# A change to a kernel

A Trainium2 kernel in raw Bass. Each change is traced through the code before it is run; then its result is given, and at the end why.

## The inputs

From the reference program:

~~~python
D_MODEL = 1024
BATCH = 1
SEQ = 512
DEPTH = 1
LRU_WIDTH = D_MODEL * 5 // 4
LRU_HEADS = 10
LRU_HEAD_DIM = LRU_WIDTH // LRU_HEADS
LRU_C = 8.0
LRU_CONV = 4
POOL_WIDTH = D_MODEL
POOL_WINDOWS = (2, 4, 8, 16)
POOL_GROUPS = len(POOL_WINDOWS)
POOL_GROUP_DIM = POOL_WIDTH // POOL_GROUPS
N_BRANCHES = 2
IN_WIDTH = LRU_WIDTH + POOL_WIDTH + N_BRANCHES * D_MODEL
D_FF = D_MODEL * 11 // 4
FFN_CONV = 3
RMS_EPS = 1e-6
SSM_WIDTH = 512
SSM_GROUP = 16
SSM_GROUPS = SSM_WIDTH // SSM_GROUP
SSM_STATE = 64
ATT_HEADS = 8
ATT_HEAD_DIM = 64
ATT_WIDTH = ATT_HEADS * ATT_HEAD_DIM
KV_LATENT = 128
IDX_HEADS = 4
IDX_HEAD_DIM = 64
TOPK_MAX = 256
Q_BLOCK = 128
FFN_HIDDEN = ((-(-8 * D_MODEL // 3) + 255) // 256) * 256
IN_SIZES = (SSM_WIDTH, ATT_WIDTH, KV_LATENT, IDX_HEADS * IDX_HEAD_DIM, IDX_HEAD_DIM, IDX_HEADS, D_MODEL, D_MODEL)
D_IN = sum(IN_SIZES)
EPS = 1e-6
_drawn_inputs = setup_inputs
def setup_inputs(seed=0):
    out = dict(first_inputs(seed))
    for name, value in second_inputs(seed + 1).items():
        if name != "x":
            out[name + "_2"] = value
    return out
def setup_inputs(seed=0):
    import zlib
    import numpy as np
    out = dict(_drawn_inputs(seed))
    spreads = {}
    factors = {'b_gate': 8.0,
     'ba_f': 8.0,
     'bx_f': 8.0,
     'ba_b': 8.0,
     'bx_b': 8.0,
     'b_pool': 8.0,
     'conv_f_b': 7.528,
     'b_mod_2': 5.779,
     'norm1_g_2': 8.0,
     'ssm_a_re_2': 64.0,
     'ssm_a_im_2': 64.0,
     'ssm_log_dt_2': 64.0,
     'ssm_b_re_2': 64.0,
     'ssm_b_im_2': 64.0,
     'ssm_c_re_2': 64.0,
     'ssm_c_im_2': 64.0,
     'b_ssm_glu_2': 46.898,
     'kv_norm_g_2': 8.0,
     'idx_k_norm_g_2': 8.0,
     'norm2_g_2': 3.892}
    for name, (base, spread) in spreads.items():
        noise = np.random.default_rng([zlib.crc32(name.encode()), seed]).standard_normal(out[name].shape)
        drawn = base * np.exp(spread * noise) if base else spread * noise
        out[name] = jnp.asarray(drawn.astype(out[name].dtype))
    for name, factor in factors.items():
        out[name] = (out[name] * factor).astype(out[name].dtype)
    return out
~~~

## The kernel

This version passes the check below. Parts that the changes do not touch are left out, as marked.

~~~python
from contextlib import ExitStack
import numpy as np
import concourse.bass as bass
from concourse import mybir
F32 = mybir.dt.float32
F32R = mybir.dt.float32r
ALU = mybir.AluOpType
ACT = mybir.ActivationFunctionType
S = 512
UB = 8
NRAW = 4
NHI = 4
NLO = 4
NBLK = 1976
NUNIT = NBLK // UB
EPS = 1e-6
# ... lines 17 to 61 left out
assert not _work and _ga == 7
FIRST_IN = [("w_in", 0), ("w_in", 10), ("w_in", 1), ("w_in", 11)]
# ... lines 64 to 69 stand in the diff
    return ("mb", u % NMB) if u < 24 else ("mc", (u - 24) % NMC)
ORDER = (
# ... lines 72 to 75 left out
ROOTS = [1, 2, 3, "ki", "ck", 5, 6]
class Book:
    def __init__(self):
        self.events, self.gone, self.home, self.before, self.real = {}, {}, {}, {}, False
    def note(self, name, event):
        if self.real:
            assert self.events[name] == event, name
        else:
            assert name not in self.events, name
            self.events[name] = event
# ... lines 86 to 88 left out
    def at(self, *name):
        return self.events[name] if self.real else self.events.get(name, (None, 0))
    def freed(self, *name):
        most = {}
        for b in self.before[name]:
            for sem, n in self.gone[b] if self.real else self.gone.get(b, ()):
                if n > most.get(id(sem), (sem, 0))[1]:
                    most[id(sem)] = (sem, n)
        return list(most.values())
class Sig:
    def __init__(self, book, sem, by=1):
        self.book, self.sem, self.by, self.n = book, sem, by, 0
    def tick(self, name=None, *freed):
        self.n += self.by
        if name:
            self.book.note(name, (self.sem, self.n))
        self.release(*freed)
        return self.sem, self.by
    def note(self, *name):
        self.book.note(name, (self.sem, self.n))
# ... lines 109 to 111 left out
    def now(self):
        return self.sem, self.n
class Eng:
    def __init__(self, eng):
        self.eng, self.seen = eng, {}
    def wait_ge(self, *events):
        for sem, value in events:
            if value > self.seen.get(id(sem), 0):
                self.seen[id(sem)] = value
                self.eng.wait_ge(sem, value)
class Counting:
    def done(self, *args, **kw):
        return self
    then_inc = wait_ge = matmul = transpose = activation = preload_act_table = dma_start = done
# ... lines 126 to 133 stand in the diff
            if b % UB == 0:
                out += self.ahead(b)
        self.blocks += n
        return out
    def ahead(self, b=None):
        last = min((self.blocks if b is None else b) // UB + self.depth, NUNIT)
        out = list(range(self.next, last))
        self.next = max(self.next, last)
        return out
class Kit:
    def __init__(self, nc, top, x_d, w_d, mod_d, cond_d, vec_d, cst_d, inv_d, ssm_d, uk_d, spill_d,
# ... lines 145 to 153 left out
        self.at, self.freed = book.at, book.freed
# ... lines 155 to 159 left out
        self.pe_done, self.act_done = sig("pe_done"), sig("act_done")
        self.dve_done, self.pool_done = sig("dve_done"), sig("pool_done")
        self.w_hi, self.w_neg = sig("w_hi"), sig("w_neg")
        self.w_lo = [sig(f"w_lo{i}", 16) for i in range(NLO)]
# ... lines 164 to 175 left out
        def sb(name, shape, dt=F32):
            return top.enter_context(nc.sbuf_tensor(name, shape, dt))
        self.banks = [top.enter_context(nc.psum_tensor(f"ps{i}", [128, S], F32))[:, :]
                      for i in range(NBANK)]
        self.raw = sb("raw", [128, NRAW, UB * 128])
        self.whi = sb("whi", [128, NHI, UB * 128], F32R)
        self.wlo = sb("wlo", [128, NLO, UB * 128], F32R)
# ... lines 183 to 185 left out
        self.ident, self.ones, self.tri = (self.cst[:, i, :] for i in range(3))
        self.base = (nc.sbuf_base + 31) // 32 * 32
        self.slots = (nc.sbuf_usable_end - self.base) // (4 * S)
        self.made = {}
        self.bank = {}
    def vc(self, name, j=0, n=1):
        return self.vec[:, VOFF[name] + j:VOFF[name] + j + n]
    def sm(self, name, j=0, n=1):
        return self.sml[:, SOFF[name] + j:SOFF[name] + j + n]
    def place(self, i, n):
        if (i, n) not in self.made:
            self.made[i, n] = [self.nc.alloc_sbuf_tensor_at(
                f"pl_{k}{i}_{n}", [128, n * S], t, offset=self.base + 4 * S * i)[:, :]
                for k, t in (("f", F32), ("r", F32R))]
        return self.made[i, n]
    def sb(self, *name):
        return self.place(*self.book.home[name])[0]
    def sr(self, *name):
# ... lines 204 to 209 stand in the diff
    def put(name, i, n, old):
        assert name not in home, name
        home[name] = (i, n)
        before[name] = [o for o in dict.fromkeys(old) if o is not None]
    def take(*name):
        i, old = free.pop(0)
        put(name, i, 1, [old])
# ... lines 217 to 225 left out
    def give(*name):
        i, n = home[name]
        free.extend((i + j, name) for j in range(n))
# ... lines 229 to 234 left out
    def squares(n, m, keep=0):
        take("sq", n, m)
        if m != keep:
# ... lines 238 to 245 stand in the diff
            take("nf", n, m)
            give("nf", n, m)
    for m in range(8):
        take("x0", m)
# ... lines 250 to 252 left out
    rows(1)
    normed(1, "h1")
# ... lines 255 to 347 left out
    for m in range(8):
        squares("g", m)
        squares(3, m)
        next(consts, None)
# ... lines 352 to 356 left out
    for j in range(22):
        give_pair("act1", j)
# ... lines 359 to 366 stand in the diff
    def s5():
        def outputs(s):
# ... lines 369 to 392 left out
    def dsa():
# ... lines 394 to 397 left out
        take("sq", "ki", 0)
        yield
# ... lines 400 to 408 stand in the diff
        run([("pt",)], 4)
        for t in (3, 2, 1):
# ... lines 411 to 415 left out
            for rnd in (2, 5, 8, 11, 14):
                if t == 3 and rnd == 2:
                    take("ck")
                    take("sq", "ck", 0)
# ... lines 420 to 428 stand in the diff
            for n in ("scr", "wk", "e1"):
                give(n, t)
# ... lines 431 to 503 left out
    rows(5)
    normed(5, "h5")
    for j in range(22):
        take("f2", j)
        pair("act2", j)
        give("f2", j)
        if j == 11:
            for i in range(NMC):
                give("mc", i)
# ... lines 513 to 521 stand in the diff
    free = [(i, None) for i in range(NBANK)]
    ready = set()
    k.plan.clear()
    def take(*tile):
        i, old = free.pop(0)
        k.bank[tile] = i
        k.book.before[tile] = [old] if old else []
        T.wait_ge(*k.freed(*tile))
        return k.banks[i]
    def give(*tile):
        free.append((k.bank[tile], tile))
    def block(tile, kk, pair, out, start, stop):
# ... lines 534 to 536 left out
        wh, wl = k.whi[:, u % NHI, c], k.wlo[:, u % NLO, c]
        if j == 0:
            T.wait_ge(at("w_hi", u), at("w_lo", u))
        T.wait_ge(at(pair, kk, "hi"))
        matmul(out, wh, sr(pair, kk, "hi"), start=start, stop=False)
        matmul(out, wl, sr(pair, kk, "hi"), start=False, stop=False)
        T.wait_ge(at(pair, kk, "lo"))
        mm = matmul(out, wh, sr(pair, kk, "lo"), start=False, stop=stop)
        if stop or j == UB - 1:
# ... lines 546 to 556 stand in the diff
        outs = []
        for kk in range(8):
            for n, t in enumerate(tiles):
                if kk == 0:
                    outs.append(take(*t))
                block(t, kk, pair, outs[n], kk == 0, kk == 7)
# ... lines 563 to 588 stand in the diff
        if kind == "ga":
            tile("w_in", 18 + i, range(8), "h1")
        elif kind == "pool":
            tile("w_in", 10 + i, range(8), "h1")
        elif kind == "lru_in":
            tile("w_in", i, range(8), "h1")
# ... lines 595 to 603 left out
        else:
            tile("w_in", 26 + i, range(8), "h1")
            tile("p_b", i, range(8), "yb")
    done.release(*[("yb", t, h) for t in range(8) for h in ("hi", "lo")])
    for m in range(8):
        if m == 7:
            tile("w_in", 25, range(8), "h1")
        tile("p_a", m, range(10), "hs")
# ... lines 612 to 620 stand in the diff
        tile("w_up", j, range(8), "h2")
        tile("w_up", 22 + j, range(8), "h2")
    done.release(*[("h2", i, h) for i in range(8) for h in ("hi", "lo")])
    def turn_b(c):
        b = take("s5_turn", c)
        T.wait_ge(at("s5_b"))
        for j in range(4):
            mm = transpose(b[:, 128 * j:128 * j + 128],
                           k.ssm[:, c, 4 * j:4 * j + 4, :].rearrange("p s n -> p (s n)"), k.ident)
# ... lines 630 to 641 stand in the diff
    def s5():
        def outputs(s):
            j, i = divmod(s, 4)
            rows = slice(32 * i, 32 * i + 32)
# ... lines 646 to 648 left out
            T.wait_ge(at("z_re", s), at("z_im", s))
            matmul(y[rows], k.ssm[:, 2, s, :], sb("q1", s), start=True, stop=False,
# ... lines 651 to 657 left out
        for s in range(16):
            j, i = divmod(s, 4)
            rows = slice(32 * i, 32 * i + 32)
            for c in range(2):
                b = take("bu", c, s)
                T.wait_ge(at("xs", j), at("s5_bt", 1))
# ... lines 664 to 675 left out
    def dsa():
# ... lines 677 to 682 left out
        T.wait_ge(at("kw"))
        for t in range(4):
            mm = transpose(b[:, 128 * t:128 * t + 128], sb("kw")[:, 128 * t:128 * t + 128], k.ident)
# ... lines 686 to 692 stand in the diff
        yield
        yield
        for t in (3, 2, 1):
            kmax = 128 * (t + 1)
            for hh in range(4):
                rows = slice(64 * (hh % 2), 64 * (hh % 2) + 64)
                b = take("rel_ps", t, hh)
                T.wait_ge(at("qi", hh // 2), at("ki"), at("ki_2"))
                matmul(b[:, 0:kmax], sb("qi", hh // 2)[rows, 128 * t:128 * t + 128],
                       sb("kw")[rows, 0:kmax], start=True, stop=True).then_inc(
                    *done.tick(("rel_ps", t, hh)))
                give("rel_ps", t, hh)
            for rnd in (2, 5, 8, 11, 14):
# ... lines 706 to 712 stand in the diff
                elif t == 3 and rnd == 8:
                    b = take("ck_turn")
                    T.wait_ge(at("ck"))
                    for q in range(4):
                        mm = transpose(b[:, 128 * q:128 * q + 128],
                                       sb("ck")[:, 128 * q:128 * q + 128], k.ident)
                    mm.then_inc(*done.tick(("ck_turn",)))
# ... lines 720 to 725 left out
        def latent(hh):
            rows = slice(64 * (hh % 2), 64 * (hh % 2) + 64)
            b = take("ql_ps", hh)
            T.wait_ge(at("qt", hh // 2), at("uk"))
            matmul(b, k.uk[rows, 0, 128 * (hh // 2):128 * (hh // 2) + 128],
                   sb("qt", hh // 2)[rows], start=True, stop=True).then_inc(
                *done.tick(("ql_ps", hh), *([("qt", hh // 2)] if hh % 2 else [])))
            give("ql_ps", hh)
        def scores(hh):
            for t in (3, 2, 1, 0):
                b = take("sc", hh, t)
                T.wait_ge(at("ql", hh), at("ck"))
                matmul(b[:, 0:128 * (t + 1)], sb("ql", hh)[:, 128 * t:128 * t + 128],
                       sb("ck")[:, 0:128 * (t + 1)], start=True, stop=True).then_inc(
# ... lines 740 to 747 left out
        for hh in range(8):
            rows = slice(64 * (hh % 2), 64 * (hh % 2) + 64)
# ... lines 750 to 753 left out
            for t in (3, 2, 1, 0):
                b = take("p_turn", hh, t)
                T.wait_ge(at("p", hh, t))
                for q in range(t + 1):
                    mm = transpose(b[:, 128 * q:128 * q + 128],
# ... lines 759 to 764 left out
            for q in range(4):
                mm = matmul(b[:, 128 * q:S], sb("nat")[:, 128 * q:128 * q + 128],
# ... lines 767 to 802 left out
    for c in ORDER:
        next(steps[c], None)
    done.release(*[("ys", i, h) for i in range(4) for h in ("hi", "lo")])
    for m in range(8):
# ... lines 807 to 815 stand in the diff
        tile("w_ffn_gate_2", j, range(8), "h5")
# ... lines 817 to 845 stand in the diff
        A.wait_ge(at(*made), *freed("sq", n, m))
        act(sb("sq", n, m), src, ACT.Square, scale=scale).then_inc(*done.tick(("sq", n, m)))
    def root(n, width):
        A.wait_ge(at("sums", n))
        act(sm("r", 4 * ROOTS.index(n), 4), ps("sums", n)[:, 0:4], ACT.Sqrt, bias=EPS,
            scale=1.0 / width).then_inc(*done.tick(("root", n), ("sums", n)))
    def rounded(pair, m, src, made):
# ... lines 853 to 859 stand in the diff
                act(sr(pair, m, "hi"), sb("nf", n, m), ACT.Identity, bias=shift(m)).then_inc(
                    *done.tick((pair, m, "hi")))
# ... lines 862 to 877 stand in the diff
        A.wait_ge(at("w_in", 18 + m), *freed("ga", m))
        act(sb("ga", m), ps("w_in", 18 + m), ACT.Sigmoid, bias=vc("b_gate", m)).then_inc(
            *done.tick(("ga", m), ("w_in", 18 + m)))
    for kind, i in MIX:
        if kind == "ga":
            gate_a(i)
        elif kind == "pool":
# ... lines 885 to 888 left out
            act(sb("pl", i)[:, w // 2:w // 2 + S], ps("w_in", 10 + i), ACT.Copy).then_inc(
                *done.tick(("pl_in", i), ("w_in", 10 + i)))
        elif kind == "lru_in":
# ... lines 892 to 894 left out
            act(sb("xa", i), ps("w_in", i), ACT.Identity, bias=vc("conv_a_b", i),
                scale=vc("conv_a_w", 20 + i)).then_inc(*done.tick(("xa_tap", i)))
        elif kind == "lru":
            weights(4)
            for t, d, w, b in (("rr", 0, "wa_f", "ba_f"), ("rr", 1, "wa_b", "ba_b"),
                               ("ii", 0, "wx_f", "bx_f"), ("ii", 1, "wx_b", "bx_b")):
                A.wait_ge(at(w, i), *freed(t, d, i))
                act(sb(t, d, i), ps(w, i), ACT.Sigmoid, bias=vc(b, i)).then_inc(
                    *done.tick((t, d, i), (w, i)))
            for d in range(2):
                A.wait_ge(at("rr", d, i), at("lam"), *freed("th", d, i))
                act(sb("th", d, i), sb("rr", d, i), ACT.Tanh,
                    scale=sm("half8", 10 * d + i)).then_inc(*done.tick(("th", d, i)))
            for d in range(2):
                A.wait_ge(at("th", d, i))
                act(sb("rr", d, i), sb("rr", d, i), ACT.Exp,
                    scale=sm("neg8", 10 * d + i)).then_inc(*done.tick(("decay", d, i)))
# ... lines 912 to 951 left out
    def up(j):
# ... lines 953 to 955 left out
        act(sb("up", j), ps("w_up", j), ACT.Identity, bias=vc("conv_f_b", j),
            scale=vc("conv_f_w", 44 + j)).then_inc(*done.tick(("up_tap", j)))
# ... lines 958 to 964 left out
        up(22 + j)
# ... lines 966 to 982 stand in the diff
        act(sb("xs", j), ps("w_in_2", j), ACT.Copy).then_inc(
# ... lines 984 to 1001 left out
    def proj(tile, w, scale=1.0, made=None):
        weights(8)
        A.wait_ge(at("w_in_2", w), *freed(*tile))
        act(sb(*tile), ps("w_in_2", w), ACT.Copy, scale=scale).then_inc(
            *done.tick(made or tile, ("w_in_2", w)))
    def dsa():
        proj(("qi", 0), 9, 0.125)
        proj(("qi", 1), 10, 0.125)
# ... lines 1010 to 1016 stand in the diff
            ps("kw_turn").rearrange("p (t n) -> p t n", t=4)[:, :, 64:68], ACT.Copy,
            scale=0.5).then_inc(*done.tick(("wi",), ("kw_turn",)))
        yield
        root("ki", 64)
# ... lines 1021 to 1023 left out
        A.wait_ge(at("ki"), at("wi"), at("kw_turn"))
        A.eng.dma_start(sb("kw")[64:128], sb("kw")[0:64]).then_inc(*k.ki_in.tick(("ki_2",)))
        yield
        for t in (3, 2, 1):
# ... lines 1028 to 1032 left out
                    *done.tick(("relu", t, hh), ("rel_ps", t, hh)))
            for rnd in (2, 5, 8, 11, 14):
# ... lines 1035 to 1041 stand in the diff
                    yield
                elif t == 3 and rnd == 8:
                    A.wait_ge(at("ck_turn"), *freed("nat"))
                    act(sb("nat"), ps("ck_turn"), ACT.Copy).then_inc(
# ... lines 1046 to 1050 left out
        def latent(hh):
            A.wait_ge(at("ql_ps", hh), *freed("ql", hh))
            act(sb("ql", hh), ps("ql_ps", hh), ACT.Copy).then_inc(
                *done.tick(("ql", hh), ("ql_ps", hh)))
        def scores(hh):
            for t in (3, 2, 1, 0):
                kmax = 128 * (t + 1)
                A.wait_ge(at("p_max", hh, t))
                act(sb("fs", hh, t)[:, 0:kmax], sb("fs", hh, t)[:, 0:kmax], ACT.Exp,
                    bias=sm("nm", 4 * (hh % 2) + t),
# ... lines 1061 to 1099 left out
    def glu():
        for m in range(8):
# ... lines 1102 to 1107 left out
            act(sb("side", m), ps("w_ssm_glu_2", 8 + m), ACT.Sigmoid,
                bias=vc("b_ssm_glu_2", 8 + m)).then_inc(
# ... lines 1110 to 1120 left out
        rounded("mg2", m, sb("side", m), ("merge2", m))
    for m in range(8):
        weights(8)
        square(5, m, sb("xw", m), ("x", 5, m), last=m == 7)
    root(5, 1024)
    normed(5, "h5", lambda m: sm("mod", 24 + m))
    for j in range(22):
# ... lines 1128 to 1133 left out
            weights(8)
        rounded("act2", j, sb("f2", j), ("f2", j))
# ... lines 1136 to 1142 stand in the diff
def vector_engine(k, V):
    at, sb, sr, ps, freed, vc, sm, done = k.at, k.sb, k.sr, k.ps, k.freed, k.vc, k.sm, k.dve_done
# ... lines 1145 to 1163 stand in the diff
        V.wait_ge(at(pair, m, "hi"), *freed(pair, m, "lo"))
        tt(sr(pair, m, "lo"), src, sr(pair, m, "hi").bitcast(F32), ALU.subtract).then_inc(
            *done.tick((pair, m, "lo"), *freed_by))
    def halves(pair, m, src, *freed_by):
        V.wait_ge(done.now(), *freed(pair, m, "hi"))
        copy(sr(pair, m, "hi"), src).then_inc(*done.tick((pair, m, "hi")))
        rest(pair, m, src, *freed_by)
    def normed(n, pair, xname, made, gain, shift=None):
        for m in range(8):
            V.wait_ge(at("rows", n), at(*made, m), *freed("nf", n, m))
            stt(sb("nf", n, m), sb(xname, m), gain(m), ps("rows", n), ALU.mult,
                ALU.mult).then_inc(*done.tick(("nf", n, m), *([("rows", n)] if m == 7 else [])))
            if shift:
                V.wait_ge(at(pair, m, "hi"), *freed(pair, m, "lo"))
                stt(sr(pair, m, "lo"), sb("nf", n, m), shift(m), sr(pair, m, "hi").bitcast(F32),
                    ALU.add, ALU.subtract).then_inc(*done.tick((pair, m, "lo"), ("nf", n, m)))
# ... lines 1180 to 1190 stand in the diff
    V.wait_ge(done.now())
    tt(t0, t0, lam, ALU.min).then_inc(*done.tick(("lam_min",)))
    normed(1, "h1", "x0", ("x0",), lambda m: vc("g_mix", m))
    done.release(*[("x0", m) for m in range(8)])
    V.wait_ge(at("lam_exp"))
    ts(t2, t1, 2.0, None, ALU.add).then_inc(*done.tick())
    V.wait_ge(done.now())
    reciprocal(t2, t2).then_inc(*done.tick())
# ... lines 1199 to 1204 left out
    for q in (17, 15, 13, 11, 9, 7, 5, 3, 1):
# ... lines 1206 to 1208 left out
        ts(t3, t3, 1.0 / q, None, ALU.add).then_inc(*done.tick())
# ... lines 1210 to 1212 left out
    ts(t2, lam, -1.0, 0.0, ALU.mult, ALU.max).then_inc(*done.tick())
# ... lines 1214 to 1216 left out
    ts(sm("half8", 0, 20), t3, 4.0, None, ALU.mult).then_inc(*done.tick())
    ts(sm("neg8", 0, 20), t3, -8.0, None, ALU.mult).then_inc(*done.tick(("lam",)))
# ... lines 1219 to 1292 left out
    def constants():
        are, aim = vc("ssm_a_re_2", 0, 16), vc("ssm_a_im_2", 0, 16)
        dt, ang, kk, rr, lre, lim, den, ta, tb, cre, cim, mag = (
# ... lines 1296 to 1402 left out
    def mod_step(n=1):
        nonlocal steps
        for u in range(steps, steps + n):
# ... lines 1406 to 1408 left out
            last = 19 <= u < 24 or u >= 38
# ... lines 1410 to 1414 left out
    def mod_bias(first, n):
        V.wait_ge(at("mod_used", first + n - 1))
        tt(sm("mod", first, n), sm("mod", first, n), vc("b_mod_2", first, n), ALU.add).then_inc(
            *done.tick(("mod_cols", first)))
    consts = constants()
    for m in range(8):
# ... lines 1421 to 1426 left out
        next(consts)
        if m > 2:
            mod_step()
    for m in range(8):
        V.wait_ge(at("w_out", m), at("x", 1, m))
        tt(sb("x", m), sb("x", m), ps("w_out", m), ALU.add).then_inc(
            *done.tick(("x", 2, m), ("w_out", m)))
        add_square(2, m)
# ... lines 1435 to 1441 stand in the diff
        f, b = sb("up", j), ps("w_up", j)
        V.wait_ge(at("up_tap", j))
        stt(f[:, 1:S], b[:, 0:S - 1], vc("conv_f_w", j), f[:, 1:S], ALU.mult, ALU.add).then_inc(
            *done.tick())
        V.wait_ge(done.now())
        stt(f[:, 0:S - 1], b[:, 1:S], vc("conv_f_w", 88 + j), f[:, 0:S - 1], ALU.mult,
# ... lines 1448 to 1453 left out
    for j in range(22):
# ... lines 1455 to 1460 left out
        if j == 11:
# ... lines 1462 to 1467 left out
            tt(sm("gs1", 0, 8), sm("gs1", 0, 8), vc("g_final", 0, 8), ALU.mult).then_inc(
# ... lines 1469 to 1472 left out
    def s5_matrices():
# ... lines 1474 to 1483 left out
        tt(bre, bre, t2v, ALU.subtract).then_inc(*done.tick())
        tt(bim, bim, tv, ALU.add).then_inc(*done.tick())
        ts(k.ssm[:, 3], k.ssm[:, 3], -1.0, None, ALU.mult).then_inc(
            *done.tick(("s5_b",), ("sq5", 0), ("sq5", 1), ("ssm",)))
    for m in range(8):
        V.wait_ge(at("w_down", m), at("x_back", m))
# ... lines 1490 to 1513 stand in the diff
            ALU.mult).then_inc(*done.tick(("x", 4, m), *([("rows", "g")] if m == 7 else [])))
    def s5():
        def outputs(s):
            if s % 4 == 3:
                j = s // 4
                V.wait_ge(at("s5_y", j), at("xs", j))
                stt(sb("xs", j), sb("xs", j), vc("ssm_d_2", j), ps("s5_y", j), ALU.mult,
# ... lines 1521 to 1555 left out
    def dsa():
        yield
        yield
# ... lines 1559 to 1565 stand in the diff
            ALU.mult, ALU.mult).then_inc(*done.tick(("ki",), ("rows", "ki")))
        yield
# ... lines 1568 to 1570 left out
        ts(masks[:, 0:128], k.tri, 3.3e-9, None, ALU.mult).then_inc(*done.tick(("mask", 0)))
        for t in (3, 2, 1):
            kmax = 128 * (t + 1)
            scr, wk, e1 = (sb(n, t)[:, 0:kmax] for n in ("scr", "wk", "e1"))
            for hh in range(4):
                w = sm("wi", 4 * t + hh)
                V.wait_ge(at("relu", t, hh), at("wi"))
                if hh == 0:
                    ts(scr, scr, w, None, ALU.mult).then_inc(*done.tick())
# ... lines 1580 to 1588 left out
            for rnd in range(16):
# ... lines 1590 to 1594 left out
                    cur = wk
                if rnd in (2, 5, 8, 11, 14):
# ... lines 1597 to 1603 stand in the diff
                            ALU.mult).then_inc(*done.tick(("ck",), ("rows", "ck")))
# ... lines 1605 to 1608 left out
            ts(mk, scr, thr, None, ALU.is_gt, ALU.add, accum_out=need).then_inc(*done.tick())
            counted = done.now()
            ts(e1, scr, thr, None, ALU.is_equal).then_inc(*done.tick())
            equal = done.now()
            V.wait_ge(counted)
            ts(need, need, -1.0, 128.0, ALU.mult, ALU.add).then_inc(*done.tick())
# ... lines 1615 to 1622 left out
            ts(mk, mk, -1.0, BIG, ALU.add, ALU.mult).then_inc(
# ... lines 1624 to 1683 left out
    def gated_add(col, m, w, old, new, n):
        V.wait_ge(at(w, m), at("x", old, m))
        stt(sb("xw", m), ps(w, m), sm("mod", col + m), sb("xw", m), ALU.mult, ALU.add).then_inc(
# ... lines 1687 to 1689 left out
    for m in range(8):
        gated_add(16, m, "w_out_2", 4, 5, 5)
        if m < 6:
            mod_step(2)
        if m == 6:
            mod_bias(24, 16)
            V.wait_ge(at("mod_cols", 24))
# ... lines 1697 to 1703 stand in the diff
        V.wait_ge(at("silu", j), at("w_ffn_up_2", j))
        tt(sb("f2", j), ps("w_ffn_up_2", j), sb("f2", j), ALU.mult).then_inc(
            *done.tick(("f2", j), ("w_ffn_up_2", j)))
        rest("act2", j, sb("f2", j), ("f2", j))
        if 4 <= j < 12:
            mod_step()
    mod_bias(40, 8)
    V.wait_ge(at("mod_cols", 40))
# ... lines 1712 to 1726 stand in the diff
            P.eng.dma_start(k.wlo[:, u % NLO, :].bitcast(F32), k.raw[:, u % NRAW, :],
                            accum_op=ALU.add).then_inc(*k.w_lo[u % NLO].tick(("w_lo", u)))
    def weights(n):
        halves(units.due(n))
    def normed():
        halves(units.ahead())
        weights(32)
# ... lines 1734 to 1739 stand in the diff
            weights(16)
# ... lines 1741 to 1751 left out
    def load_table(s):
        if s < 16:
            P.wait_ge(*([at("back_im", s - 3)] if s > 2 else freed("tbuf")), at("tab_out", s))
            P.eng.dma_start(sb("tbuf")[:, 2 * S * (s % 3):2 * S * (s % 3 + 1)],
                            k.tab_d[s]).then_inc(*k.tab_in[s % 3].tick(("tab", s)))
    def s5():
        def outputs(s):
            if s % 4 == 3:
                j = s // 4
                P.wait_ge(at("ys", j, "hi"), *freed("ys", j, "lo"))
                tt(sr("ys", j, "lo"), sb("xs", j), sr("ys", j, "hi").bitcast(F32),
                   ALU.subtract).then_inc(*done.tick(("ys", j, "lo"), ("xs", j)))
        for s in range(3):
            load_table(s)
        for s in range(16):
            q1, q2, q3, q4 = (sb(f"q{i}", s) for i in (1, 2, 3, 4))
            yield
            P.wait_ge(at("turn_re", s))
# ... lines 1770 to 1807 left out
    def glu():
        for m in range(8):
# ... lines 1810 to 1813 left out
            P.wait_ge(at("glu_out", m), at("sg", m))
# ... lines 1815 to 1819 left out
    for c in ORDER:
        if c == "g":
            left -= 1
        if c != "g" or left >= 0:
            next(steps[c], None)
# ... lines 1825 to 1830 stand in the diff
    units = Units(NRAW - 1)
    def load(u):
        if u < NUNIT:
            if u >= NRAW:
                Q.wait_ge(at("w_lo", u - NRAW), at("w_hi", u - NRAW))
            dma(k.raw[:, u % NRAW, :], k.w_d[u]).then_inc(*k.raw_in[u % NRAW].tick(("raw", u)))
    def weights(n):
        for u in units.due(n):
            load(u + NRAW)
    def normed():
        for u in units.ahead():
            load(u + NRAW)
        weights(32)
    for m in range(4, 8):
        dma(sb("x0", m), k.x_d[m]).then_inc(*k.x_in[m].tick(("x0", m)))
# ... lines 1846 to 1859 left out
    def load_mod(n=1):
        nonlocal loads
        for u in range(loads, loads + n):
            last = u - (NMB if u < 24 else NMC)
# ... lines 1864 to 1905 left out
        dma(sb("xw", m), k.xs_d[m]).then_inc(*k.x_in[m].tick(("x_back", m)))
# ... lines 1907 to 1979 left out
        dma(k.out_d[m], sb("xw", m)).then_inc(*k.y_out[0].tick(("y", m)))
# ... lines 1981 to 2006 left out
def lay_out(inputs, plan):
    f = {k: np.asarray(v) for k, v in inputs.items()}
    one = {k: v[0] for k, v in f.items() if k not in ("x", "g_final", "final_g_2", "c_2")}
    ki = np.zeros((1024, 3584), np.float32)
# ... lines 2011 to 2086 left out
~~~

## The check

Each version is built for the chip and then run in the instruction-level simulator with its race detector on. The run must end, and the outputs must be finite and agree with the reference within bounds. A version can fail by a data race, a semaphore race, a deadlock, NaN or inf, wrong values, a read of memory that it has not written, or a refusal by the build. The simulator fills memory that was never written with NaN and refuses most reads of bytes that still belong to an earlier tile.

## Change 1, to the kernel above

~~~diff
--- before.py
+++ after.py
@@ -64,6 +64,7 @@
 FIRST_UP = [("w_up", 0), ("w_up", 22), ("w_up", 1), ("w_up", 23)]
 FIRST_IN_2 = [("w_in_2", 0), ("w_in_2", 1), ("w_in_2", 2), ("w_in_2", 3)]
 FIRST_FFN_2 = [("w_ffn_gate_2", 0), ("w_ffn_up_2", 0), ("w_ffn_gate_2", 1), ("w_ffn_up_2", 1)]
+X_ORDER = (0, 4, 1, 5, 2, 6, 3, 7)
 UP_STEPS = tuple(int(j > 1 and j % 2 == 0) for j in range(22))
 NMB, NMC = 5, 10
 def mod_home(u):
@@ -126,8 +127,8 @@
     tensor_tensor = tensor_scalar = scalar_tensor_tensor = tensor_tensor_scan = tensor_copy = done
     reciprocal = memset = max = match_replace = tensor_tensor_reduce = done
 class Units:
-    def __init__(self, depth):
-        self.blocks, self.next, self.depth = 0, 0, depth
+    def __init__(self, depth, made=0):
+        self.blocks, self.next, self.depth = 0, made, depth
     def due(self, n):
         out = []
         for b in range(self.blocks, self.blocks + n):
@@ -204,6 +205,10 @@
         return self.place(*self.book.home[name])[1]
     def ps(self, *name):
         return self.banks[self.bank[name]]
+    def factor(self, n, t=0, cols=1):
+        if n == 3:
+            return self.sm("r2", t, cols)
+        return self.sm("r", 4 * ROOTS.index(3 if n == "g" else n) + t, cols)
 def layout(k):
     home, before = k.book.home, k.book.before
     free = [(i, None) for i in range(k.slots)]
@@ -238,8 +243,6 @@
             give("sq", n, m)
     def rows(n):
         give("sq", n, 0)
-        take("diag", n)
-        give("diag", n)
     def normed(n, pairs):
         run([(pairs, m, h) for m in range(8) for h in ("hi", "lo")], 16)
         for m in range(8):
@@ -359,8 +362,6 @@
     give("sq", "g", 0)
     rows(3)
     normed(3, "u")
-    take("diag", "g")
-    give("diag", "g")
     for j in range(4):
         take("xs", j)
     run([("tbuf",)], 6)
@@ -400,9 +401,7 @@
         yield
         give("sq", "ki", 0)
         yield
-        take("diag", "ki")
-        yield
-        give("diag", "ki")
+        yield
         yield
         yield
         run([("masks",)], 3)
@@ -420,9 +419,7 @@
                 if t == 3 and rnd == 5:
                     give("sq", "ck", 0)
                     yield
-                    take("diag", "ck")
                     yield
-                    give("diag", "ck")
                 if t == 3 and rnd == 8:
                     take("nat")
                 yield
@@ -513,9 +510,12 @@
             give("cond", 1)
     for m in range(8):
         give_pair("h5", m)
+    for m in range(2):
+        take("xg", m)
     for m in range(8):
         squares(6, m)
     rows(6)
+    take("row", 6)
 def tensor_engine(k, T):
     at, sb, sr, done = k.at, k.sb, k.sr, k.pe_done
     matmul, transpose = T.eng.matmul, T.eng.transpose
@@ -546,11 +546,13 @@
             mm.then_inc(*done.tick(tile if stop else None))
         if j == UB - 1:
             done.note("unit", u)
-    def tile(w, m, ks, pair):
+    def tile(w, m, ks, pair, norms=()):
         if (w, m) in ready:
             return
         out = take(w, m)
         for kk in ks:
+            if norms and kk == ks[-1]:
+                sums(norms, 0)
             block((w, m), kk, pair, out, kk == ks[0], kk == ks[-1])
         give(w, m)
     def first(tiles, pair):
@@ -563,26 +565,40 @@
         for t in tiles:
             give(*t)
             ready.add(t)
-    def squares_sum(norms, rows=128):
-        b = take("sums", norms[0])
-        for n in norms:
-            T.wait_ge(at("sq_sum", n))
-        T.wait_ge(at("ones"))
+    def sums(norms, m, first=0, last=7):
+        if m == first:
+            take("sums", norms[0])
+        b = k.ps("sums", norms[0])
         for i, n in enumerate(norms):
+            T.wait_ge(at("sq", n, m) if m != 0 or last == first or n == 1 else at("sq_part", n))
             for t in range(4):
                 c = 4 * i + t
-                mm = matmul(b[:, c:c + 1], sb("sq", n, 0)[0:rows, 128 * t:128 * t + 128],
-                            k.ones[0:rows, 0:1], start=True, stop=True)
-        mm.then_inc(*done.tick(("sums", norms[0]), *[("sq", n, 0) for n in norms]))
-        give("sums", norms[0])
-    def to_rows(n):
-        b = take("rows", n)
-        T.wait_ge(at("diag", n))
-        matmul(b, k.ones, sb("diag", n), start=True, stop=True).then_inc(
-            *done.tick(("rows", n), ("diag", n)))
-        give("rows", n)
+                mm = matmul(b[:, c:c + 1], sb("sq", n, m)[:, 128 * t:128 * t + 128], k.ones[:, 0:1],
+                            start=m == first and c == 0, stop=m == last and c == 4 * len(norms) - 1)
+            mm.then_inc(*done.tick(None, ("sq", n, m)))
+        if m == last:
+            done.note("sums", norms[0])
+            give("sums", norms[0])
+    def sums_of(n, rows):
+        b = take("sums", n)
+        T.wait_ge(at("sq", n, 0))
+        for t in range(4):
+            mm = matmul(b[:, t:t + 1], sb("sq", n, 0)[0:rows, 128 * t:128 * t + 128],
+                        k.ones[0:rows, 0:1], start=True, stop=True)
+        mm.then_inc(*done.tick(("sums", n), ("sq", n, 0)))
+        give("sums", n)
+    def to_rows(n, copy=None):
+        b = take("rows", copy or n)
+        T.wait_ge(at("inv_rms2") if n == 3 else at("inv_rms", 3 if n == "g" else n))
+        for t in range(4):
+            mm = matmul(b[:, 128 * t:128 * t + 128],
+                        k.factor(n, t).broadcast_to([128, 128]), k.ident, start=True, stop=True)
+        mm.then_inc(*done.tick(("rows", copy or n)))
+        give("rows", copy or n)
+    T.wait_ge(at("ones"))
+    for m in X_ORDER:
+        sums([1], m, X_ORDER[0], X_ORDER[-1])
     T.wait_ge(at("ident"), at("tri"))
-    squares_sum([1])
     to_rows(1)
     first(FIRST_IN, "h1")
     for kind, i in MIX:
@@ -612,9 +628,9 @@
     done.release(*[("hs", i, h) for i in range(10) for h in ("hi", "lo")])
     done.release(*[("h1", i, h) for i in range(8) for h in ("hi", "lo")])
     for m in range(8):
-        tile("w_out", m, range(8), "mg1")
+        tile("w_out", m, range(8), "mg1", [2] if m == 7 else ())
     done.release(*[("mg1", i, h) for i in range(8) for h in ("hi", "lo")])
-    squares_sum([2])
+    sums([2], 7)
     to_rows(2)
     first(FIRST_UP, "h2")
     for j in range(22):
@@ -630,12 +646,12 @@
         mm.then_inc(*done.tick(("s5_turn", c)))
         give("s5_turn", c)
     for m in range(8):
-        tile("w_down", m, range(22), "act1")
+        tile("w_down", m, range(22), "act1", [3, "g"] if m == 7 else ())
         if m == 5:
             turn_b(0)
             turn_b(1)
     done.release(*[("act1", i, h) for i in range(22) for h in ("hi", "lo")])
-    squares_sum([3, "g"])
+    sums([3, "g"], 7)
     to_rows(3)
     first(FIRST_IN_2, "u")
     to_rows("g")
@@ -686,7 +702,7 @@
         mm.then_inc(*done.tick(("kw_turn",)))
         give("kw_turn")
         yield
-        squares_sum(["ki"], 64)
+        sums_of("ki", 64)
         yield
         yield
         to_rows("ki")
@@ -706,7 +722,7 @@
                 if t == 3 and rnd == 2:
                     tile("w_in_2", 8, range(8), "u")
                 elif t == 3 and rnd == 5:
-                    squares_sum(["ck"])
+                    sums_of("ck", 128)
                     yield
                     yield
                     to_rows("ck")
@@ -807,9 +823,9 @@
         tile("w_attn_proj_2", m, range(4), "att")
     done.release(*[("att", i, h) for i in range(4) for h in ("hi", "lo")])
     for m in range(8):
-        tile("w_out_2", m, range(8), "mg2")
+        tile("w_out_2", m, range(8), "mg2", [5] if m == 7 else ())
     done.release(*[("mg2", i, h) for i in range(8) for h in ("hi", "lo")])
-    squares_sum([5])
+    sums([5], 7)
     to_rows(5)
     first(FIRST_FFN_2, "h5")
     for j in range(22):
@@ -817,29 +833,28 @@
         tile("w_ffn_up_2", j, range(8), "h5")
     done.release(*[("h5", i, h) for i in range(8) for h in ("hi", "lo")])
     for m in range(8):
-        tile("w_ffn_down_2", m, range(22), "act2")
-    squares_sum([6])
+        tile("w_ffn_down_2", m, range(22), "act2", [6] if m == 7 else ())
+    sums([6], 7)
     to_rows(6)
+    to_rows(6, "6 again")
     assert len(k.plan) == NBLK
 def scalar_engine(k, A):
     at, sb, sr, ps, freed, vc, sm, done = k.at, k.sb, k.sr, k.ps, k.freed, k.vc, k.sm, k.act_done
     act = A.eng.activation
-    his, los = Units(NHI), Units(NLO)
-    def rounded_weights(due, neg):
+    units = Units(NHI, NHI)
+    def rounded_half(u):
+        A.wait_ge(at("raw", u))
+        if u >= NHI:
+            A.wait_ge(at("unit", u - NHI))
+        act(k.whi[:, u % NHI, :], k.raw[:, u % NRAW, :], ACT.Copy).then_inc(
+            *k.w_hi.tick(("w_hi", u)))
+    def rounded_weights(due):
         for u in due:
-            A.wait_ge(at("raw", u))
-            if u >= NHI:
-                A.wait_ge(at("unit", u - NHI))
-            act(k.whi[:, u % NHI, :], k.raw[:, u % NRAW, :], ACT.Copy).then_inc(
-                *k.w_hi.tick(("w_hi", u)))
-        for u in neg:
-            A.wait_ge(at("raw", u))
-            if u >= NLO:
-                A.wait_ge(at("unit", u - NLO))
+            rounded_half(u)
             act(k.wlo[:, u % NLO, :], k.raw[:, u % NRAW, :], ACT.Copy, scale=-1.0).then_inc(
                 *k.w_neg.tick(("w_neg", u)))
     def weights(n):
-        rounded_weights(his.due(n), los.due(n))
+        rounded_weights(units.due(n))
     def square(n, m, src, made, scale=1.0, last=False):
         if last:
             A.eng.preload_act_table(ACT.Sqrt)
@@ -853,7 +868,7 @@
         A.wait_ge(at(*made), *freed(pair, m, "hi"))
         act(sr(pair, m, "hi"), src, ACT.Copy).then_inc(*done.tick((pair, m, "hi")))
     def normed(n, pair, shift=None):
-        rounded_weights(his.ahead(), los.ahead())
+        rounded_weights(units.ahead())
         for m in range(8):
             A.wait_ge(at("nf", n, m), *freed(pair, m, "hi"))
             if shift:
@@ -862,16 +877,20 @@
             else:
                 act(sr(pair, m, "hi"), sb("nf", n, m), ACT.Copy).then_inc(
                     *done.tick((pair, m, "hi")))
-        weights(32)
+            weights(4)
     for m in range(4):
         A.eng.dma_start(sb("x0", m), k.x_d[m]).then_inc(*k.x_in[m].tick(("x0", m)))
-    for m in range(8):
-        square(1, m, sb("x0", m), ("x0", m), last=m == 7)
+    for m in range(4):
+        square(1, m, sb("x0", m), ("x0", m), last=m == 0)
+    rounded_half(0)
+    rounded_half(1)
+    root(1, 1024)
+    rounded_half(2)
+    rounded_half(3)
     A.wait_ge(at("vec"), at("ident"), at("tri"))
-    root(1, 1024)
+    normed(1, "h1")
     A.wait_ge(at("lam_min"))
     act(sm("t1", 0, 20), sm("t0", 0, 20), ACT.Exp).then_inc(*done.tick(("lam_exp",)))
-    normed(1, "h1")
     done.release(*[("x0", m) for m in range(8)])
     def gate_a(m):
         weights(8)
@@ -966,17 +985,18 @@
     gelu(21)
     for m in range(8):
         weights(22)
-        square("g", m, sb("xw", m), ("x", 3, m), scale=vc("g_final", m))
-        square(3, m, sb("xw", m), ("x", 3, m), last=m == 7)
+        square("g", m, sb("xw", m), ("x", 3, m), scale=vc("g_final", m), last=m == 7)
+        if m < 7:
+            square(3, m, sb("xw", m), ("x", 3, m))
         if m == 5:
             for c in range(2):
                 A.wait_ge(at("s5_turn", c), *freed("ssm"))
                 act(k.bt[:, c].rearrange("p j n -> p (j n)"), ps("s5_turn", c),
                     ACT.Copy).then_inc(*done.tick(("s5_bt", c), ("s5_turn", c)))
+    A.wait_ge(at("mean2"))
+    act(sm("r2", 0, 4), sm("r2", 0, 4), ACT.Sqrt, bias=EPS * EPS, scale=1.0 / 1024).then_inc(
+        *done.tick(("root2",)))
     root(3, 1024)
-    A.wait_ge(at("mean2"))
-    act(sm("r2", 0, 4), sm("r2", 0, 4), ACT.Sqrt, bias=EPS, scale=1.0 / 1024).then_inc(
-        *done.tick(("root2",)))
     normed(3, "u", lambda m: sm("mod", m))
     for j in range(4):
         A.wait_ge(at("w_in_2", j), *freed("xs", j))
@@ -1010,7 +1030,6 @@
         yield
         proj(("kw",), 11)
         square("ki", 0, sb("kw"), ("kw",))
-        done.note("sq_sum", "ki")
         yield
         A.wait_ge(at("kw_turn"))
         act(sm("wi", 0, 16).rearrange("p (t n) -> p t n", t=4),
@@ -1035,7 +1054,6 @@
                 if t == 3 and rnd == 2:
                     proj(("ck",), 8, made=("ck_in",))
                     square("ck", 0, sb("ck"), ("ck_in",))
-                    done.note("sq_sum", "ck")
                 elif t == 3 and rnd == 5:
                     root("ck", 128)
                     yield
@@ -1136,7 +1154,13 @@
     for m in range(8):
         weights(22)
         square(6, m, sb("xw", m), ("x", 6, m), last=m == 7)
+        if m < 2:
+            A.wait_ge(*freed("xg", m))
+            act(sb("xg", m), sb("xw", m), ACT.Copy, scale=vc("final_g_2", m)).then_inc(
+                *done.tick(("xg", m)))
     root(6, 1024)
+    A.wait_ge(at("rows", "6 again"), *freed("row", 6))
+    act(sb("row", 6), ps("rows", "6 again"), ACT.Copy).then_inc(*done.tick(("row", 6)))
     for m in (1, 3, 5, 7):
         A.wait_ge(at("x", 7, m))
         A.eng.dma_start(k.out_d[m], sb("xw", m)).then_inc(*k.y_out[1].tick(("y", m)))
@@ -1145,19 +1169,16 @@
     tt, ts, stt = V.eng.tensor_tensor, V.eng.tensor_scalar, V.eng.scalar_tensor_tensor
     scan, copy, memset = V.eng.tensor_tensor_scan, V.eng.tensor_copy, V.eng.memset
     reciprocal = V.eng.reciprocal
-    def add_square(n, m, last=7):
-        if m:
+    def add_square(n, m):
+        if 0 < m < 7:
             V.wait_ge(at("sq", n, m), at("sq", n, 0), done.now())
             tt(sb("sq", n, 0), sb("sq", n, 0), sb("sq", n, m), ALU.add).then_inc(
-                *done.tick(("sq_sum", n) if m == last else None, ("sq", n, m)))
-    def diagonal(n, cols, made):
-        V.wait_ge(at(*made), *freed("diag", n))
-        tt(sb("diag", n).rearrange("p (t n) -> p t n", t=4),
-           k.ident.unsqueeze(1).broadcast_to([128, 4, 128]),
-           cols.unsqueeze(2).broadcast_to([128, 4, 128]), ALU.mult).then_inc(
-            *done.tick(("diag", n)))
+                *done.tick(("sq_part", n) if m == 6 else None, ("sq", n, m)))
+    def square(n, m, x, made):
+        V.wait_ge(at(*made), *freed("sq", n, m))
+        tt(sb("sq", n, m), x, x, ALU.mult).then_inc(*done.tick(("sq", n, m)))
     def inverse(n):
-        r = sm("r", 4 * ROOTS.index(n), 4)
+        r = k.factor("g" if n == 3 else n, 0, 4)
         V.wait_ge(at("root", n))
         reciprocal(r, r).then_inc(*done.tick(("inv_rms", n)))
     def rest(pair, m, src, *freed_by):
@@ -1180,11 +1201,10 @@
             else:
                 rest(pair, m, sb("nf", n, m), ("nf", n, m))
     memset(k.ones, 1.0).then_inc(*done.tick(("ones",)))
-    for m in range(8):
-        add_square(1, m)
+    for m in range(4, 8):
+        square(1, m, sb("x0", m), ("x0", m))
+    inverse(1)
     V.wait_ge(at("vec"), at("ident"), at("tri"))
-    inverse(1)
-    diagonal(1, sm("r", 0, 4), ("inv_rms", 1))
     lam = vc("lam_f", 0, 20)
     t0, t1, t2, t3 = (sm(f"t{i}", 0, 20) for i in range(4))
     ts(t0, lam, -1.0, None, ALU.mult).then_inc(*done.tick())
@@ -1435,7 +1455,6 @@
         if m < 7:
             mod_step()
     inverse(2)
-    diagonal(2, sm("r", 4, 4), ("inv_rms", 2))
     normed(2, "h2", "x", ("x", 2), lambda m: vc("g_ffn", m))
     done.release(*[("x", m) for m in range(8)])
     def up(j):
@@ -1490,24 +1509,22 @@
         tt(sb("xw", m), sb("xw", m), ps("w_down", m), ALU.add).then_inc(
             *done.tick(("x", 3, m), ("w_down", m)))
         add_square("g", m)
+        if m == 7:
+            square(3, 7, sb("xw", 7), ("x", 3, 7))
         add_square(3, m)
         next(consts, None)
         if m == 4:
             s5_matrices()
-    r1, r2, b = sm("r", 8, 4), sm("r2", 0, 4), ps("sums", 3)
+    r2, b = k.factor(3, 0, 4), ps("sums", 3)
+    V.wait_ge(at("sums", 3))
+    ts(r2, b[:, 0:4], EPS, None, ALU.mult).then_inc(*done.tick())
+    V.wait_ge(done.now())
+    tt(r2, r2, b[:, 4:8], ALU.add).then_inc(*done.tick(("mean2",), ("sums", 3)))
+    V.wait_ge(at("root2"))
+    reciprocal(r2, r2).then_inc(*done.tick(("inv_rms2",)))
     inverse(3)
-    V.wait_ge(at("inv_rms", 3))
-    tt(r2, r1, r1, ALU.mult).then_inc(*done.tick())
-    V.wait_ge(done.now())
-    tt(r2, b[:, 4:8], r2, ALU.mult).then_inc(*done.tick(("mean2",), ("sums", 3)))
-    V.wait_ge(at("root2"))
-    reciprocal(r2, r2).then_inc(*done.tick())
-    V.wait_ge(done.now())
-    tt(r2, r2, r1, ALU.mult).then_inc(*done.tick(("inv_rms2",)))
-    diagonal(3, r2, ("inv_rms2",))
     V.wait_ge(at("gain1"))
     normed(3, "u", "xw", ("x", 3), lambda m: sm("gs1", m), lambda m: sm("mod", m))
-    diagonal("g", r1, ("inv_rms", 3))
     for m in range(8):
         V.wait_ge(at("rows", "g"), at("x", 3, m))
         stt(sb("xw", m), sb("xw", m), vc("g_final", m), ps("rows", "g"), ALU.mult,
@@ -1559,7 +1576,6 @@
         yield
         yield
         inverse("ki")
-        diagonal("ki", sm("r", 4 * ROOTS.index("ki"), 4), ("inv_rms", "ki"))
         yield
         V.wait_ge(at("rows", "ki"), at("kw_turn"))
         stt(sb("kw")[0:64], sb("kw")[0:64], vc("idx_k_norm_g_2")[0:64], ps("rows", "ki")[0:64],
@@ -1597,7 +1613,6 @@
                     if t == 3 and rnd == 5:
                         yield
                         inverse("ck")
-                        diagonal("ck", sm("r", 4 * ROOTS.index("ck"), 4), ("inv_rms", "ck"))
                         yield
                         V.wait_ge(at("rows", "ck"))
                         stt(sb("ck"), sb("ck"), vc("kv_norm_g_2"), ps("rows", "ck"), ALU.mult,
@@ -1697,7 +1712,6 @@
             stt(sm("gs2", 0, 8), sm("mod", 32, 8), 1.0, vc("norm2_g_2", 0, 8), ALU.add,
                 ALU.mult).then_inc(*done.tick(("gain2",)))
     inverse(5)
-    diagonal(5, sm("r", 4 * ROOTS.index(5), 4), ("inv_rms", 5))
     V.wait_ge(at("gain2"))
     normed(5, "h5", "xw", ("x", 5), lambda m: sm("gs2", m), lambda m: sm("mod", 24 + m))
     for j in range(22):
@@ -1712,15 +1726,14 @@
     for m in range(8):
         gated_add(40, m, "w_ffn_down_2", 5, 6, 6)
     inverse(6)
-    diagonal(6, sm("r", 4 * ROOTS.index(6), 4), ("inv_rms", 6))
-    for m in range(8):
+    for m in range(2, 8):
         V.wait_ge(at("rows", 6), at("x", 6, m))
         stt(sb("xw", m), sb("xw", m), vc("final_g_2", m), ps("rows", 6), ALU.mult,
             ALU.mult).then_inc(*done.tick(("x", 7, m)))
 def gpsimd_engine(k, P):
     at, sb, sr, freed, done = k.at, k.sb, k.sr, k.freed, k.pool_done
     tt = P.eng.tensor_tensor
-    units = Units(NLO)
+    units = Units(NLO, NLO)
     def halves(due):
         for u in due:
             P.wait_ge(at("w_neg", u))
@@ -1734,6 +1747,10 @@
     P.eng.dma_start(k.vec[:, :], k.vec_d).then_inc(*k.vec_in.tick(("vec",)))
     P.eng.dma_start(k.ident, k.cst_d[0]).then_inc(*k.ident_in.tick(("ident",)))
     P.eng.dma_start(k.tri, k.cst_d[1]).then_inc(*k.tri_in.tick(("tri",)))
+    for u in range(NLO):
+        P.wait_ge(at("w_hi", u))
+        tt(k.wlo[:, u, :], k.raw[:, u, :], k.whi[:, u, :].bitcast(F32), ALU.subtract).then_inc(
+            *done.tick(("w_lo", u)))
     normed()
     for kind, i in MIX:
         if kind == "bb":
@@ -1825,6 +1842,9 @@
     weights(32 + 64)
     normed()
     weights(42 * 8 - 16 + 8 * 22)
+    for m in range(2):
+        P.wait_ge(at("row", 6), at("xg", m), at("sq", 6, m))
+        tt(sb("xw", m), sb("xg", m), sb("row", 6), ALU.mult).then_inc(*done.tick(("x", 7, m)))
 def sync_engine(k, Q):
     at, sb, freed = k.at, k.sb, k.freed
     dma = Q.eng.dma_start
~~~

### Trace

1. Hunks in order.
- Globals: `X_ORDER`. `Units` gains `made`. `Kit.factor` selects `r2` for 3, and `r` columns otherwise.
- Layout: all `diag` tiles go, with the yields kept in number. `xg` 0 and 1 and `row` 6 are added.
- PE: `tile` gains `norms`; `squares_sum` becomes `sums` and `sums_of`; `to_rows` multiplies a broadcast factor by the identity.
- ScalarE: one `units`, `rounded_half`, `weights(4)` per `normed` step, a new start order, the g/3 squares, a new `r2` root, and the `xg` and `row` copies.
- VectorE: `add_square` only for 0 < m < 7, a `square`, no `diagonal`, new `r2` arithmetic, final loop 2..7.
- GpSimd: `Units(NLO, NLO)`, four direct `wlo` subtractions, two final multiplies.

2. `sums` in PSUM. For norm 1 the order is 0,4,1,5,2,6,3,7. `start` is true only at m=0, c=0. The Trainium skill's PSUM page says that `first_mm` clears the bits of the whole bank over the written quadrants. So c=1..3 at m=0 find clear bits and overwrite, and m=4 onwards adds. For `[3, "g"]`, c runs 0..7 with one start at c=0, and m=7 adds to all eight columns. Is the sum complete? VectorE folds m=1..6 into `sq` 0 and names `sq_part` at m=6; PE adds 0 and 7. All eight are counted once.

3. Does another start hit that bank between `sums(norms, 0)` and `sums(norms, 7)`? The bank is popped by `take` while `(w, 7)` still holds its own, and is given only at m == last. The remaining block of tile 7 writes the tile's bank. Separate.

4. Is there a deadlock at `sums(norms, 0)` before the last block of tile 7? It needs `sq_part`, so `x` 6 and the ScalarE squares of m=6, so tile 6, already finished by PE. ScalarE's `weights(22)` for m=6 asks at most for unit b//8 - 1 with b inside tile 6, which PE has passed. No cycle appears.

5. Releases. `done.tick(None, ("sq", n, m))` releases each square that PE reads: all of norm 1, and 0 and 7 of the others. VectorE releases 1..6. `freed` would raise a KeyError on a missing one, and each index has one. With `last`, `done.note("sums", ...)` records the value of the final increment; `root` and the `r2` code wait on it.

6. `sums_of("ki", 64)` waits `at("sq", "ki", 0)`, which ScalarE's `square` ticks, so the removed `sq_sum` notes are not missed. Each column has start and stop, as before. The generators: `ki` in layout had five yields and keeps five; `ck` keeps two around the removed pair.

7. `to_rows`. out[m, n] = sum over k of factor[k] * ident[k, n] = factor[n]. Four starts in one bank clear only bits, never data, and nothing accumulates afterwards, so columns 0..511 hold the row. `ident` is waited for before `to_rows(1)`. The factor's writer is `inverse` (`inv_rms`), or the reciprocal named `inv_rms2` for 3; "g" reads `r` at column 8, where `root(3)` and `inverse(3)` work. `r` columns are distinct per root, so no later write meets the PE read.

8. The combined factor. Formerly r1 * 1/sqrt(Sg*r1²/1024 + eps). That equals 1/sqrt(Sg/1024 + eps*(S/1024 + eps)) = 1/sqrt((Sg + eps*S)/1024 + eps²). The new code forms `EPS * b[0:4] + b[4:8]`, with index 0 being norm 3, then Sqrt with scale 1/1024 and bias `EPS * EPS`. Algebra agrees.

9. Could ScalarE and VectorE read the sums bank together? VectorE reads it in `ts` and `tt`, ending at `mean2`. ScalarE waits `mean2` before both roots, and `root(3)` is its only read of that bank. VectorE then reads `r2` in SBUF only. The move of `root(3)` behind `mean2` closes this.

10. Is a float bias of 1e-12 acceptable? The Trainium skill's ScalarE page allows an immediate bias. How the builder forms one, and whether `EPS` is registered in omitted lines, is not printed. It remains a small open risk.

11. Weights at the start. `Units(NHI, NHI)` has next=4, so `ahead()` gives range(4, 4), empty. ScalarE makes `w_hi` 0..3; GpSimd waits `w_hi`, computes raw - whi into `wlo` 0..3 and names `w_lo`. The sign is as before. Unit 4: `rounded_half(4)` waits unit 0. PE's unit 0 waited for `w_lo` 0, so GpSimd's reads of `whi` slot 0 are also behind it. Sync reloads raw slot 0 after `w_lo` 0 and `w_hi` 0. The first DMA `w_lo` is u=4, with its own semaphore at 16; `w_neg` starts at u=4 with 1. Waits look up the same book.

12. `weights(4)` in `normed(1)`. m=0: b=0..3, nothing. m=2: b=8, unit 4, needs unit 0, so h1 0 and 1, whose hi are issued and whose lo VectorE makes. m=6: b=24 asks for unit 6 and needs unit 2, blocks 16..23, h1 4 and 5. ScalarE has passed both. At the last step, m=7 adds b=28..31 only. `normed` now precedes `lam_exp`, and VectorE waits for `lam_exp` only after its own `normed(1)`; closed.

13. Norm g/3 at m=7. `sq` g 7 comes from ScalarE, `sq` 3 7 from VectorE after `x` 3 7, PE waits for both. The two need different slots; `take` after `give` pops the oldest, so they coincide only with one free slot. The total and `run` lie in omitted lines.

14. The end. `xg` m is copied by ScalarE from `xw` after `x` 6 m, with `freed("xg", m)`. `Copy` with a per-partition scale fits the affine step described for ScalarE. `row` comes from "6 again", a bank other than VectorE's `rows` 6, so the two engines' reads do not collide. GpSimd reads SBUF only and waits `row`, `xg` and `sq` 6 m before overwriting `xw` m, covering both ScalarE reads. VectorE handles 2..7, so every `x` 7 m has one writer. The store of 1 waits `at("x", 7, 1)`; the even store's wait is omitted. `row` is popped after 10 takes, with 16 slots of `h5` just given, so it should not sit on `sq` 6.

15. Weighing. The riskiest new access is the accumulating `sums` bank with a single start; `start=m == first and c == 0` and the late `give` close it. GpSimd's `whi` read is closed through PE's `w_lo` wait. The builder's treatment of the 1e-12 bias and the reshuffled layout stay open. The forecast is a pass.

Verdict before the run: it passes the check (chance of passing: 80 in 100).

### Result

The version passed the check. It also gave the right result on a Trainium2 chip.

## Why change 1 passed

A near version failed with a data race:

~~~text
PsumBankConflict: PSUM bank conflict (core 0): Activation READ(ps1) and the earlier DVE READ(ps1) both use PSUM bank 1, partitions 0-31, and nothing orders them: the earlier instruction is DVE instruction #1647 and engine Activation is only synchronized with DVE instructions through #1641.
[cut]
~~~

From that version to this one:

~~~diff
--- before.py
+++ after.py
@@ -588,12 +588,12 @@
         mm.then_inc(*done.tick(("sums", n), ("sq", n, 0)))
         give("sums", n)
-    def to_rows(n):
-        b = take("rows", n)
+    def to_rows(n, copy=None):
+        b = take("rows", copy or n)
         T.wait_ge(at("inv_rms2") if n == 3 else at("inv_rms", 3 if n == "g" else n))
         for t in range(4):
             mm = matmul(b[:, 128 * t:128 * t + 128],
                         k.factor(n, t).broadcast_to([128, 128]), k.ident, start=True, stop=True)
-        mm.then_inc(*done.tick(("rows", n)))
-        give("rows", n)
+        mm.then_inc(*done.tick(("rows", copy or n)))
+        give("rows", copy or n)
     T.wait_ge(at("ones"))
     for m in X_ORDER:
@@ -837,4 +837,5 @@
     sums([6], 7)
     to_rows(6)
+    to_rows(6, "6 again")
     assert len(k.plan) == NBLK
 def scalar_engine(k, A):
@@ -1159,6 +1160,6 @@
                 *done.tick(("xg", m)))
     root(6, 1024)
-    A.wait_ge(at("rows", 6), *freed("row", 6))
-    act(sb("row", 6), ps("rows", 6), ACT.Copy).then_inc(*done.tick(("row", 6)))
+    A.wait_ge(at("rows", "6 again"), *freed("row", 6))
+    act(sb("row", 6), ps("rows", "6 again"), ACT.Copy).then_inc(*done.tick(("row", 6)))
     for m in (1, 3, 5, 7):
         A.wait_ge(at("x", 7, m))
~~~

The easiest place to break is the end, where two engines need the row of norm 6. VectorE reads `ps("rows", 6)` in `for m in range(2, 8)`, six instructions. ScalarE needs the same values in SBUF for GpSimd, which cannot read PSUM.

`to_rows(6, "6 again")` makes a second product. `free.pop(0)` with `free.append` in `give` hands it a different bank from the one `("rows", 6)` has just returned, since the other tiles have been given back too. ScalarE waits for and reads only `"6 again"`.

In the near version ScalarE read `ps("rows", 6)` itself. Its only waits were on the PE product and on `freed("row", 6)`, so nothing ordered it against VectorE's reads. The message says this: Activation READ(ps1) against DVE READ(ps1), with Activation synchronized only through #1641 while the earlier read is #1647. #1647 is likely one of the six `stt` reads.

The rule is that two engines may not use one PSUM bank in the same partitions unordered, reads included. The message states it, and the Trainium skill's PSUM page agrees, per bank and quadrant.

The trace in hindsight. The forecast was right. Step 14 decided the place that the near version broke: "6 again" is "a bank other than VectorE's `rows` 6, so the two engines' reads do not collide". Step 15 named the accumulating `sums` bank as riskiest instead; steps 2 and 3 close that one soundly. The recounts hold: five and two yields in the layout's hunks, unit 6 waiting for blocks 16..23, ten takes before `row`. The pass settles the open doubts of steps 10 and 13, the bias `EPS * EPS` and the reshuffled slots. Step 13 rested in part on left-out lines, as it said, and step 14 left the even store's wait unseen.

To carry over. When work on a PSUM result is split so that a second engine also reads it, list every reader of that bank by engine and find either a wait that orders them or a separate bank; two reads conflict as well.
